# A change to a kernel

A Trainium2 kernel in raw Bass. Each change is traced through the code before it is run; then its result is given, and at the end why.

## The inputs

From the reference program:

~~~python
D_MODEL = 1024
BATCH = 1
SEQ = 512
DEPTH = 2
GRID_W = 64
CTX_LEN = 256
N_MIXERS = 2
N_GLA_LAYERS = (DEPTH + 1) // 2
N_MLA_LAYERS = DEPTH // 2
EPS = 1e-6
GLA_HEADS = 4
GLA_DK = D_MODEL // 2 // GLA_HEADS
GLA_DV = D_MODEL // GLA_HEADS
GLA_GATE_RANK = 16
GLA_GATE_NORMALIZER = 16.0
GLA_CHUNK = 64
GLA_IN = 2 * GLA_HEADS * GLA_DK + 2 * GLA_HEADS * GLA_DV
MLA_HEADS = 8
MLA_NOPE = 128
MLA_ROPE = 64
MLA_QK = MLA_NOPE + MLA_ROPE
MLA_V = 128
MLA_Q_RANK = 384
MLA_KV_RANK = 256
MLA_DOWN = MLA_Q_RANK + MLA_KV_RANK + MLA_ROPE
ROPE_THETA = 10000.0
ROPE_FREQS = MLA_ROPE // 4
Q_BLOCK = 128
D_FF = 2816
CONV_W = 3
HEAD_DIM = 64
SWA_Q_HEADS = 8
SWA_KV_HEADS = 2
WINDOW = 128
BLOCK = 128
DIFF_HEADS = 4
DIFF_QK_DIM = 64
DIFF_V_DIM = 2 * DIFF_QK_DIM
D_FF_2 = ((8 * D_MODEL // 3 + 127) // 128) * 128
CONV_WIDTH = 3
NEG = -1e30
SWA_Q = SWA_Q_HEADS * HEAD_DIM
SWA_KV = SWA_KV_HEADS * HEAD_DIM
DIFF_Q = DIFF_HEADS * 2 * DIFF_QK_DIM
DIFF_V = DIFF_HEADS * DIFF_V_DIM
def setup_inputs(seed=0):
    out = dict(first_inputs(seed))
    for name, value in second_inputs(seed + 1).items():
        if name != "x":
            out[name + "_2"] = value
    return out
def setup_inputs(seed=0):
    import zlib
    import numpy as np
    out = dict(_drawn_inputs(seed))
    spreads = {}
    factors = {'gla_gate_b': 4.126,
     'gla_out_norm': 4.358,
     'mla_q_lora_norm': 8.0,
     'mla_kv_lora_norm': 3.168,
     'mla_q_norm': 8.0,
     'mla_k_norm': 8.0,
     'ffn_conv_b': 3.029,
     'qn_a_2': 8.0,
     'kn_a_2': 8.0,
     'sink_2': 8.0,
     'qn_b_2': 5.516,
     'kn_b_2': 5.922,
     'lk2_2': 4.175,
     'subln_2': 3.916,
     'g_ffn_2': 3.25,
     'conv_b_2': 4.673}
    for name, (base, spread) in spreads.items():
        noise = np.random.default_rng([zlib.crc32(name.encode()), seed]).standard_normal(out[name].shape)
        drawn = base * np.exp(spread * noise) if base else spread * noise
        out[name] = __import__('jax').numpy.asarray(drawn.astype(out[name].dtype))
    for name, factor in factors.items():
        out[name] = (out[name] * factor).astype(out[name].dtype)
    return out
~~~

## The kernel

This version passes the check below. Parts that the changes do not touch are left out, as marked.

~~~python
from contextlib import ExitStack
import numpy as np
import concourse.bass as bass
from concourse import mybir
F32 = mybir.dt.float32
F32R = mybir.dt.float32r
I32 = mybir.dt.int32
ALU = mybir.AluOpType
ACT = mybir.ActivationFunctionType
AX = mybir.AxisListType
P = 128
D = 1024
DT = D // P
NX, NC_ = 512, 256
NT = NX + NC_
SEG_X, SEG_C = (0, NX), (NX, NT)
# ... lines 17 to 22 stand in the diff
FH = FT // 2
CHUNK = 64
GH = 4
# ... lines 26 to 29 left out
ARENA = 32768
# ... lines 31 to 34 left out
FFN_T = (33, 135)
PACKED = ((0, 25), (93, 136), (195, 229), (289, 323))
LN_EXP_SET = 6
# ... lines 38 to 77 left out
def wait(eng, point):
    if point is not None:
        eng.wait_ge(*point)
class Counts:
    def __init__(self, sems):
        self.sems, self.n, self.passed = sems, {k: 0 for k in sems}, []
    def at(self, name, lag=0, on=None):
        v = self.n[name] - lag
        return (self.sems[on or name], v) if v > 0 else None
    def next(self, name, by=1):
        self.n[name] += by
        return self.at(name)
    def out(self, name, by=1):
        self.n[name] += by
        self.passed = [*self.passed[-1:], self.at(name)]
        return self.sems[name], by
# ... lines 94 to 110 left out
    for half in range(2):
# ... lines 112 to 130 left out
        for part in range(2):
# ... lines 132 to 205 left out
    def normed(dst, gain, dmas=1):
        return dict(kind="norm", k=8, dmas=dmas, segs=ONLY_X, half=True, dim=64, gain=gain, dst=dst, rope=dst)
    def turned(dst, pitch):
        return dict(kind="turn", k=8, dmas=1, segs=ONLY_X, dst=dst, pitch=pitch)
# ... lines 210 to 215 left out
def build(nc, A, out):
    ctx = ExitStack()
    with ctx:
# ... lines 219 to 224 left out
        AR = sb("arena_r", [P, ARENA], F32R)
        WL = sb("w_lo", [P, RING], F32R)
        WH = sb("w_hi", [P, RING], F32R)
        X = sb("X", [P, DT, NT])
        T = sb("temps", [P, 6, NT])
        SQSUM = sb("square_sum", [P, NT])
        CF = sb("fixed_constants", [P, C_FIX])
        CP = sb("phase_constants", [P, PC])
        MOD = sb("modulation", [P, 2 * 48 * 2])
        GAIN = sb("norm_gains", [P, 64])
        CS = sb("silu_c", [P, 2 * DT + 30])
        ADA_IN = sb("modulation_weights", [P, 1024])
        ST = sb("row_stats", [P, 64])
# ... lines 238 to 245 left out
        def v_(name, i=0, n=1):
            return VT[:, col[name] + i:col[name] + i + n]
# ... lines 248 to 250 left out
        START = [0]
# ... lines 252 to 263 left out
        PS = ctx.enter_context(nc.psum_tensor("psum", [P, 8, 512], F32))
        PSF = PS[:, :, :].rearrange("p b n -> p (b n)")
        HALF = NT // 2
        def seg_n(s):
            return s[1] - s[0]
        def pair(q):
            return PSF[:, q * 1024 + 128:q * 1024 + 128 + NT]
        def flat(q):
            return PSF[:, q * 1024:q * 1024 + NT]
        def pieces(segs):
            if segs is SHIFTED:
                return ((0, HALF), (HALF, HALF + 2))
            if segs is SHIFTED_X:
                return ((0, NX // 2), (NX // 2, NX // 2 + 2))
            return ((0, HALF), (HALF, HALF)) if segs is ALL else ((0, NX),)
# ... lines 279 to 284 stand in the diff
            if segs is ALL:
                return pair((t + upper) % slots)
            if slots == 4:
                return PS[:, upper + t % 4, :]
            return PS[:, (upper + 2 * (t - upper)) % 4, :] if upper else PS[:, 2 * (t % 2), :]
        def raw(t):
# ... lines 291 to 297 left out
        def r_(start, size):
            return AR[:, start:start + size]
        def hi_of(nt):
            return lambda k, a=0, n=None: r_(k * nt + a, n or nt)
        def lo_of(nt):
            return lambda k, a=0, n=None: r_(8 * nt + k * nt + a, n or nt)
# ... lines 304 to 309 left out
        MIX_BLOCKS, FFN_BLOCKS, FFN_LEAD = 32, 48, 4
        C_ROWS, MIX0 = (28672, 29216), 24576
        def ada_block(b):
            if b < MIX_BLOCKS:
                return f_(MIX0 + b % 4 * 1024, 1024)
# ... lines 315 to 327 stand in the diff
        def halves(ap):
            return ap.rearrange("p (a b) -> p a b", a=2)
        RS = X[:, 0:2, NX:NT]
        SCALED = [ADA_IN[:, 0:NX], ADA_IN[:, NX:2 * NX]]
        QA0, KA0, VA0, QB0, KB0, VB0, PT2, E2 = 8192, 10240, 10752, 11264, 13312, 15360, 17408, 19456
        names = """setup_dma x_in0 x_in1 x_in2 x_in3 x_in4 x_in5 x_in6 x_in7 pc_dma w_in0 w_in1 w_in2 w_in3 w_in4 w_in5 ada_in0 ada_in1 ada_in2 ada_in3 ada_in4 ada_in5 ada_in6 ada_in7 rows_in rows_silu block_in0 block_in1 block_in2 block_in3 late_in0 late_in1 out_dma w2_dma
            vt_in ready act_own dve_own w_hi w_lo lin_done free_a free_v
# ... lines 335 to 341 stand in the diff
        def conv_col(kind, l, tap, part, half, i):
            if kind == 1:
                return v_("conv_w", l * 132 + tap * 44 + part * FT + half * FH + i)
# ... lines 345 to 376 left out
        LATENTS = ((3, NX, LC0, 384, CNQ0), (2, NT, LC0 + 3 * NX, 256, CN0), (1, NT, LC0 + 3 * NX + 2 * NT, 64, None))
        E1 = [T[:, 2 + n, :] for n in range(4)]
        KV_ROOT, KPE_ROOT, KPE_SQ = (f_(a, NT) for a in (6144, 9216, 8448))
# ... lines 380 to 394 left out
        BAND = 9
        def band_step(n):
# ... lines 397 to 405 stand in the diff
        @block.sync
        def _(sp):
            C = Counts(sems)
            def load(t):
                if FREED[t] > 0:
                    sp.wait_ge(sems["lin_done"], FREED[t])
                src = weights[START[t]:START[t + 1]].rearrange("(p n) -> p n", p=P)
                sp.dma_start(raw(t), src).then_inc(*C.out(f"w_in{t % N_IN}", 16))
            sp.dma_start(VT[:, :], A["vectors"]).then_inc(*C.out("vt_in", 16))
            xt = A["xt"].rearrange("p (k n) -> p k n", n=NT)
            for k in range(DT):
                sp.dma_start(X[:, k, :], xt[:, k, :]).then_inc(*C.out(f"x_in{k}", 16))
# ... lines 418 to 451 left out
                    sp.wait_ge(sems["rope_made"], MLA_ROPES)
# ... lines 453 to 459 left out
        def _(pool):
            C = Counts(sems)
            pool.dma_start(CF[:, :], const[:, 0:C_FIX]).then_inc(*C.out("setup_dma", 16))
            def swap_rows(to, dst, landed):
                for row in range(2):
                    pool.dma_start(to[row:P:2, :], AF[1 - row:P:2, dst:dst + NX]).then_inc(*C.out(landed, 16))
            def swap(dst, made, turned):
                pool.wait_ge(sems["tail_made"], made)
                if turned >= 2:
                    pool.wait_ge(sems["rope_made"], turned)
                swap_rows(ROTATED[turned % 2], dst, f"rot_in{turned % 2}")
            pool.wait_ge(sems["kpe_made"], 1)
# ... lines 472 to 482 left out
        @block.tensor
        def _(pe):
# ... lines 485 to 496 stand in the diff
                    if ready is not None:
                        pe.wait_ge(*ready(k))
                    c = slice(k * P, (k + 1) * P)
                    for t in tiles:
                        if inside is not None and k == 0:
                            pe.wait_ge(sems["w_lo"], t + 1)
                        for a, (w, x) in enumerate(((w_hi(t), hi), (w_hi(t), lo), (w_lo(t), hi))):
                            for s, m in pieces(segs):
                                last = mm(lin_at(t, segs, slots, upper)[:, s:s + m], w[:, c], x(k, s, m),
# ... lines 506 to 511 stand in the diff
                        between(k)
            def progress(name, n):
                base = C.n[name]
                C.n[name] += n
                return lambda k: (sems[name], base + k + 1)
            def norm_sum(segs, at=None):
                dst = at if at is not None else pair(C.n["lin_done"] % 4) if segs is ALL else PS[:, 4, :]
                pe.wait_ge(*C.next("sq_added", 6))
                for s, n in pieces(segs):
                    mm(dst[:, s:s + n], ones, SQSUM[:, s:s + n], start=True, stop=False)
                pe.wait_ge(*C.next("res_sq", 8))
                for s, n in pieces(segs):
                    last = mm(dst[:, s:s + n], ones, T[:, 5, s:s + n], start=False, stop=True)
                last.then_inc(*C.out("sum_done"))
# ... lines 526 to 607 left out
                def at(d, t):
                    return PS[:, d, t * P:(t + 1) * P] if t < 4 else PS[:, 2, d * 256 + (t - 4) * P:d * 256 + (t - 3) * P]
# ... lines 610 to 666 left out
            def residual(segs, hi, lo, ready=None, first=1, upper=0, between=None, inside=None):
                linear(first, segs, hi, lo, "free_v", 4, ready, between, upper, inside)
                for _ in range(first, 8):
                    linear(1, segs, hi, lo, "free_v", 4, upper=upper)
            pe.wait_ge(*C.at("o_taken"))
            residual(ALL, lambda k, a, n: r_(y_tile(k // 2, k % 2) + a, n), lambda k, a, n: r_(r_tile(k // 2, k % 2) + a, n),
                     yr, 2, 3, between=last_head)
            raw_hi = lambda k, a, n: r_(RAW0 + k * NX + a, n)
# ... lines 675 to 691 stand in the diff
                def __init__(self):
                    self.n = 0
                def stage2(self, spec, behind):
                    par = self.n % 2
                    self.n += 1
                    pe.wait_ge(*C.at("free_a", lag=behind))
                    wait(pe, C.at("tail_sum", lag=1, on="tail_made"))
# ... lines 699 to 707 left out
                    last.then_inc(*C.out("tail_sum"))
            def pipeline(specs, lin):
                tail = Tail()
                for n in range(len(specs) + 1):
                    if n < len(specs):
# ... lines 713 to 722 stand in the diff
                if m == 2:
                    pe.wait_ge(*C.next("kpe_squared"))
                    pe.wait_ge(sems["rs_made"], ROOTS_AHEAD + 1)
                else:
                    pe.wait_ge(*C.next("lat_sum"))
                segs = ONLY_X if m == 0 else ALL
                dst = PS[:, 4, :] if m == 0 else pair(2)
                src = KPE_SQ if m == 2 else SQSUM
                for s, n in pieces(segs):
                    last = mm(dst[:, s:s + n], blk if m == 2 else ones, src[:, s:s + n], start=True, stop=True)
                last.then_inc(*C.out("sum_done"))
# ... lines 734 to 753 left out
                    pe.wait_ge(sems["rs_made"], ROOTS_AHEAD + 2)
            pipeline(specs, lin)
            pe.wait_ge(*C.at("tail_sum", on="tail_made"))
            pe.wait_ge(sems["rope_made"], MLA_ROPES)
# ... lines 758 to 824 left out
                        pe.wait_ge(sems["tail_rs"], normed + sum(s["kind"] == "norm" for s in specs[:n + 1]))
                    else:
                        pe.wait_ge(sems["tail_made"], tails + n + 1)
# ... lines 828 to 843 left out
                        pe.wait_ge(sems["rope_made"], turns + 5)
                        pe.wait_ge(sems["tail_made"], tails + 6)
# ... lines 846 to 883 left out
                        pe.wait_ge(sems["rope_made"], turns + 10 + j)
# ... lines 885 to 982 left out
        def _(act):
            C = Counts(sems)
            eps = CF[:, C_LAM + 5:C_LAM + 6]
            def step(out_, in_, func, signal, after=None, **kw):
                wait(act, after or C.before_last())
                act.activation(out_, in_, func, **kw).then_inc(*C.out(signal))
            def load_set(which):
                act.add_instruction(mybir.InstLoadActFuncSet(name=nc.get_next_instruction_name(), act_func_set_id=which))
            def inverse_root(dst, src, dim, signal):
                step(dst, src, ACT.Ln, "act_own", scale=1.0 / dim, bias=eps)
                step(dst, dst, ACT.Exp, signal, after=C.at("act_own"), scale=-0.5)
            def split_to(last):
                while C.n["w_hi"] <= min(last, N_TILES - 1):
                    t = C.n["w_hi"]
                    act.wait_ge(sems[f"w_in{t % N_IN}"], 16 * (t // N_IN + 1))
                    step(w_hi(t), raw(t), ACT.Copy, "w_hi")
# ... lines 999 to 1005 left out
            def norm(segs, shift, dim=D, splits=((2, 2),)):
                t, nt = C.n["lin_done"], width(segs)
                load_set(LN_EXP_SET)
                act.wait_ge(*C.next("sum_done"))
                inverse_root(T[:, 2, 0:nt], pair(t % 4) if segs is ALL else PS[:, 4, :], dim, "rs_made")
                for after, n in splits:
                    if after < 0:
                        split_to(t + n)
                for k in range(DT):
                    act.wait_ge(*C.next("t_made"))
                    for s in segs:
                        step(r_(k * nt + s[0], seg_n(s)), T[:, (0, 1, 3)[k % 3], s[0]:s[1]], ACT.Identity,
                             "h_hi" if s is segs[-1] else "act_own", bias=shift(k, s))
# ... lines 1019 to 1053 stand in the diff
            def square(m, x, nt, added, ready):
                wait(act, ready)
                if m >= 3:
                    act.wait_ge(sems["sq_added"], added + m - 2)
                step(T[:, 4 + m % 2, 0:nt] if m else SQSUM[:, 0:nt], x, ACT.Square, "res_sq")
            def ffn_up(kind, l, half, segs):
                nt = width(segs)
                for i in range(FH):
                    raw = kind == 2
                    for part in range(2):
                        t = ahead()
# ... lines 1065 to 1075 stand in the diff
                    if kind == 1 or raw:
                        act.wait_ge(*C.next("prod_made"))
                    if kind == 2:
                        act.wait_ge(*C.next("free_v"))
# ... lines 1080 to 1086 stand in the diff
                for half in range(2):
                    ffn_up(kind, l, half, segs)
                    residual(segs, half == 1 and not last, gain if half == 1 else None)
# ... lines 1090 to 1098 left out
            def mod_shift(l, kind):
                base = l * 96 + (0 if kind == 0 else 24) * 2
                return lambda k, s: MOD[:, base + 2 * k + (0 if s is SEG_X else 1):base + 2 * k + (0 if s is SEG_X else 1) + 1]
# ... lines 1102 to 1170 left out
                    step(r_(y_tile(h, v), NT), GATED[v], ACT.Copy, "h_hi")
            def taken(h):
                act.wait_ge(*C.next("o_done"))
                for n in range(2):
                    step(T[:, 4 + n, :], PSF[:, n * NT:(n + 1) * NT], ACT.Copy, "o_taken")
            def normed(h):
# ... lines 1177 to 1182 left out
                for t in range(NTT):
                    step(normed_piece(t), normed_piece(t), ACT.Identity, "on_made", after=C.at("act_own") if t == 0 else None,
                         scale=ST[:, 8 + t:9 + t])
            keys_turned(0)
            for h in range(GH):
# ... lines 1188 to 1192 left out
                taken(h)
                if h + 1 < GH:
# ... lines 1195 to 1202 stand in the diff
                    if n < len(specs):
                        par, sp_ = n % 2, specs[n]
                        t = ahead()
                        act.wait_ge(*C.at("lin_done"))
                        wait(act, C.at("tail_sum", on="tail_made"))
                        src, nt = lin_at(t, sp_["segs"], slots), width(sp_["segs"])
# ... lines 1209 to 1213 left out
                    if n >= 1:
                        par, sp_ = (n - 1) % 2, specs[n - 1]
                        C.n["tail_sum"] += 1
                        if sp_["kind"] == "norm":
                            act.wait_ge(*C.at("tail_sum"))
                            nt = width(sp_["segs"])
                            src = pair(2 + par) if sp_["segs"] is ALL else PS[:, 4 + 2 * par, :]
# ... lines 1221 to 1265 left out
            def exps(n):
                b = n % 2
                act.wait_ge(*C.next("nm_made"))
                step(E1[n % 4], flat(2 + b), ACT.Exp, "e_made", scale=SC,
                     bias=ST[:, 16 * b + 1:16 * b + 2], accum_out=ST[:, 16 * b + 2:16 * b + 3])
# ... lines 1271 to 1276 left out
            for p in range(18):
                for s in (2 * p, 2 * p + 1):
                    if s < 32:
                        exps(s)
                    if 2 <= s < 34:
# ... lines 1282 to 1289 stand in the diff
                factor()
                act.wait_ge(*C.next("lam_sum"))
# ... lines 1292 to 1294 left out
                def squared(n):
                    act.wait_ge(*C.next("raw_scaled"))
                    if n >= 2:
                        act.wait_ge(sems["tail_sum"], summed + n - 1)
                    step(T[:, n % 2, 0:NX], T[:, 2 + n % 2, 0:NX], ACT.Square if specs[n]["kind"] == "norm" else ACT.Copy, "free_a")
                def tail_root(n):
                    if specs[n]["kind"] != "norm":
                        return
                    act.wait_ge(sems["tail_sum"], summed + n + 1)
                    if n >= 2:
                        act.wait_ge(sems["tail_made"], tails + n - 1)
# ... lines 1306 to 1357 left out
                def taken(j):
                    act.wait_ge(*C.next("pv_done"))
                    if j == 3:
                        step(T[:, 1, 0:NX], PS[:, 2, :], ACT.Square, "od_made")
                    step(T[:, 0, 0:NX], PS[:, 2, :], ACT.Copy, "act_own")
                    if j < 3:
                        step(T[:, 1, 0:NX], PS[:, 2, :], ACT.Square, "od_made")
                def rooted(j):
                    act.wait_ge(*C.next("sum_done"))
                    inverse_root(T[:, 2, 0:NX], PS[:, 0 if j == 3 else 2, :], P, "sub_rs")
                def outputs(j):
                    act.wait_ge(*C.next("t_made"))
# ... lines 1370 to 1381 left out
                    if n > 4 and n % 4 == 3:
                        outputs(n // 4 - 1)
# ... lines 1384 to 1391 stand in the diff
            def step(op, signal, *args, after=None, **kw):
                wait(dve, after or C.before_last())
                op(*args, **kw).then_inc(*C.out(signal))
            tt, stt, ts, cp = dve.tensor_tensor, dve.scalar_tensor_tensor, dve.tensor_scalar, dve.tensor_copy
            def split_to(last):
                while C.n["w_lo"] <= min(last, N_TILES - 1):
                    t = C.n["w_lo"]
                    dve.wait_ge(sems["w_hi"], t + 1)
                    step(tt, "w_lo", w_lo(t), raw(t), w_hi(t).bitcast(F32), ALU.subtract)
            def ahead():
                t = C.n["lin_done"]
# ... lines 1403 to 1440 stand in the diff
                    dve.wait_ge(*C.next("res_sq"))
                step(tt, "sq_added", SQSUM[:, 0:nt], SQSUM[:, 0:nt], T[:, 4 + m % 2, 0:nt], ALU.add, after=C.at("sq_added"))
            def modulation(b):
                rows, late = vector_rows(b), b >= MIX_BLOCKS
# ... lines 1445 to 1447 left out
                for s in (1, 0) if rows < 64 else (0,):
                    dst = ada_block(b) if s == 0 else scratch.rearrange("p a n -> p (a n)")[:, 0:1024]
                    step(dve.tensor_tensor_reduce, "dve_own" if s else "mod_made", dst, ada_block(b), f_(C_ROWS[late] + s * 1024, 1024),
                         1.0, v_("b_ada", rows), ALU.mult, ALU.add, MOD[:, 2 * rows + s:2 * rows + s + 1])
            def late_modulation(t):
# ... lines 1453 to 1465 stand in the diff
                    dve.wait_ge(*C.at("lin_done"))
                    for s in segs:
# ... lines 1468 to 1482 stand in the diff
                marks = []
                for s in segs:
# ... lines 1485 to 1493 left out
            def ffn_up(kind, l, half, segs):
                nt = width(segs)
                for i in range(FH):
                    raw = kind == 2
# ... lines 1498 to 1504 stand in the diff
                            step(tt, "raw_scaled", halves(src), halves(lin_at(t, segs, 4)), RS, ALU.mult)
                        if kind == 1 or part == 0:
                            dve.wait_ge(*C.next("u_made"))
                            conv(kind, l, half, i, part, segs, src)
                        else:
                            dve.wait_ge(*C.at("lin_done"))
# ... lines 1511 to 1517 left out
                    dve.wait_ge(*C.next("act_hi"))
                    step(tt, "act_ready", r_(ACT0 + FH * nt + i * nt, nt), T[:, 3, 0:nt], r_(ACT0 + i * nt, nt).bitcast(F32),
# ... lines 1520 to 1526 stand in the diff
                    ffn_up(kind, l, half, segs)
                    if half == 1 and segs is ALL:
                        gains(1, 0)
                        gains(1, 1)
                    residual(segs, gate, half == 1 and not last, 0, next_gain if half == 1 else None)
# ... lines 1532 to 1537 left out
            def rows(k):
# ... lines 1539 to 1558 left out
            def mod_gain(l, kd):
                def g(k, s):
                    a = ((l * 2 + kd) * 2 + (0 if s is SEG_X else 1)) * 8 + k
                    return GAIN[:, a:a + 1]
                return g
            def mod_col(l, tile):
                def g(m, s):
                    a = 2 * m + (l * 96 + 2 * tile + (0 if s is SEG_X else 1))
                    return MOD[:, a:a + 1]
                return g
# ... lines 1569 to 1619 left out
                step(tt, "dve_own", tile_decay(h), chunk[:, :, 0::2], chunk[:, :, 1::2], ALU.mult)
# ... lines 1621 to 1686 left out
                    step(tt, "h_done", r_(r_tile(h, v), NT), GATED[v], r_(y_tile(h, v), NT).bitcast(F32), ALU.subtract)
# ... lines 1688 to 1691 left out
            dve.wait_ge(sems["lin_done"], 25)
# ... lines 1693 to 1697 left out
            for h in range(GH):
# ... lines 1699 to 1714 left out
                    decayed(h + 1)
                if h:
# ... lines 1717 to 1724 stand in the diff
                step(tt, "dve_own", SQSUM[:, 0:NX], KPE_TURNED if key else ROTATED[r], CP[:, PC_SIN:PC_SIN + NX], ALU.mult)
                step(tt, "dve_own", f_(dst, NX), f_(dst, NX), CP[:, PC_COS:PC_COS + NX], ALU.mult)
                step(tt, "rope_made", f_(dst, NX), f_(dst, NX), SQSUM[:, 0:NX], ALU.add, after=C.at("dve_own"))
            def pipeline(specs, latents):
                for n in range(len(specs) + 1):
# ... lines 1730 to 1732 left out
                    if 1 <= n <= len(specs):
# ... lines 1734 to 1736 left out
                        if s_["kind"] == "norm":
                            dve.wait_ge(*C.next("tail_rs"))
                            step(stt, "tail_made", f_(s_["dst"], nt), T[:, 2 + par, 0:nt], v_(s_["gain"]), T[:, 4 + par, 0:nt],
                                 ALU.mult, ALU.mult)
                        else:
                            dve.wait_ge(*C.at("tail_sum"))
# ... lines 1743 to 1747 left out
            def taken(m):
                t = C.n["lin_done"] - 1
                src = lin_at(t, SHIFTED_X if m < 3 else SHIFTED, 2)
                dve.wait_ge(*C.at("lin_done"))
                step(cp, "dve_own", down_shift(m), src[:, NX:NX + 2])
                to = down_latent(m)
                step(tt, "down_taken" if m < 3 else "dve_own", halves(to[:, 0:NX]), halves(src[:, 0:NX]), DOWN_RS[:, 0:2], ALU.mult)
                if m >= 3:
                    step(tt, "down_taken", to[:, NX:NT], src[:, NX + 2:WIDE], DOWN_RS[:, 2], ALU.mult)
# ... lines 1757 to 1814 left out
            for p in range(18):
# ... lines 1816 to 1821 left out
                if p < 16:
                    probs(2 * p)
# ... lines 1824 to 1831 stand in the diff
            for l in range(2):
                for c in range(2):
                    step(tt, "lam_in" if c else "dve_own", ST[:, 32 + c:33 + c], v_(f"lq{c + 1}", l), v_(f"lk{c + 1}", l), ALU.mult)
                t0 = ahead()
                dve.wait_ge(*C.next("rs_made"))
# ... lines 1837 to 1869 left out
                    dve.wait_ge(sems["lin_done"], t0 + n + 1)
# ... lines 1871 to 1879 left out
                        dve.wait_ge(sems["tail_sum"], tails + n + 1)
# ... lines 1881 to 1933 left out
                for n in range(16):
# ... lines 1935 to 1940 left out
                    else:
                        dve.wait_ge(*C.at("lin_done"))
# ... lines 1943 to 1947 left out
                        low(n // 4 - 2)
                low(2)
# ... lines 1950 to 1957 stand in the diff
          "lq2_2 lk2_2 subln_2 w_out_2 g_ffn_2 w_up_2 conv_w_2 conv_b_2 w_down_2").split()
def kernel(**inputs):
# ... lines 1960 to 1971 left out
~~~

## The check

Each version is built for the chip and then run in the instruction-level simulator with its race detector on. The run must end, and the outputs must be finite and agree with the reference within bounds. A version can fail by a data race, a semaphore race, a deadlock, NaN or inf, wrong values, a read of memory that it has not written, or a refusal by the build. The simulator fills memory that was never written with NaN and refuses most reads of bytes that still belong to an earlier tile. The race detector takes semaphore waits and drains, with what follows from them, as order. Queue order serves between TensorE's matmuls and transposes, except in the row-tile case below; on another engine it does not order a compute instruction's write after an earlier compute instruction's read, whatever the distance. It also counts as data races, when nothing orders them, two engines on one PSUM bank and 32-partition quadrant, reads included; two matmuls from different row tiles of one tiling mode into one bank and quadrant; and two Pool instructions in which different Q7 cores both read or both write the same 16 partitions, the cores being counted from each operand's start partition. A wait on an engine's compute instruction covers its earlier compute instructions. Most reads of SBUF or PSUM bytes last written under another tensor's name are refused, padding included.

## Change 1, to the kernel above

~~~diff
--- before.py
+++ after.py
@@ -17,6 +17,7 @@
 ALL, ONLY_X = (SEG_X, SEG_C), (SEG_X,)
 WIDE = NT + 2
 SHIFTED, SHIFTED_X = ((0, WIDE),), ((0, NX + 2),)
+FIRST_RAW = 3
 EPS = 1e-6
 FF = 2816
 FT = FF // P
@@ -279,6 +280,8 @@
         def width(segs):
             return NT if segs is ALL else NX
         def lin_at(t, segs, slots, upper=0):
+            if segs in (SHIFTED, SHIFTED_X) and slots == 4:
+                return raw_tile(ALL if segs is SHIFTED else ONLY_X, t - FFN_T[segs is SHIFTED_X])
             if segs is SHIFTED or segs is SHIFTED_X:
                 a = t % slots * 1024 + (128 if segs is SHIFTED else 256)
                 return PSF[:, a:a + segs[0][1]]
@@ -315,13 +318,35 @@
             return ADA_IN[:, :] if b % 2 else f_(C_ROWS[1] + 2048, 1024)
         V0, W0, QK0, R0, W2_0, Z1_0 = 18432, 0, 12288, 24576, 30720, 31744
         ACT0 = 12320
-        def down_row(k, lo, s=None):
-            a = (8 * lo + k) * WIDE
-            if s is None:
-                return AR[:, a:a + WIDE]
-            return r_(a, NX) if s is SEG_X else r_(a + NX + 2, NT - NX)
-        def down_shifts(lo):
-            return AR[:, 8 * lo * WIDE:8 * (lo + 1) * WIDE].rearrange("p (k n) -> p k n", n=WIDE)[:, :, NX:NX + 2]
+        def raw_rows(at, c_at, shift_at, mod, gain):
+            return dict(part=lambda k, lo, s: r_(at(k, lo) + (0 if s is SEG_X else c_at), seg_n(s)),
+                        row=lambda k, lo: lambda a, n: r_(at(k, lo) + a, n),
+                        shift=lambda k, lo: r_(at(k, lo) + shift_at, 2),
+                        mod=lambda k: MOD[:, mod + 2 * k:mod + 2 * k + 2],
+                        gain=lambda k, s: GAIN[:, (2 * gain + (s is SEG_C)) * 8 + k:(2 * gain + (s is SEG_C)) * 8 + k + 1])
+        RAW1 = 23616
+        DOWN_ROWS = raw_rows(lambda k, lo: (8 * lo + k) * WIDE, NX + 2, NX, 96, 2)
+        UP_ROWS = {ALL: raw_rows(lambda k, lo: 18432 + (2 * k + lo) * WIDE if k < 3 else (8 * lo + k) * WIDE, NX, NT, 48, 1),
+                   ONLY_X: raw_rows(lambda k, lo: RAW1 + (8 * lo + k) * (NX + 2), None, NX, 144, 3)}
+        def later_rows(gain):
+            return dict(part=lambda k, lo, s: r_(RAW0 + 8 * lo * NX + k * NX, NX), shift=None, gain=lambda k, s: gain(k))
+        def raw_of(rows, lo):
+            return lambda k, a, n: rows["row"](k, lo)(a, n)
+        def wide_of(lo):
+            return lambda k, a=0, n=NT: r_((8 * lo + k) * WIDE + a, n)
+        def raw_sum(segs):
+            return pair(0) if segs is ALL else PS[:, 7, :]
+        def raw_tile(segs, j):
+            if segs is ALL:
+                a = (FFN_T[0] + j) % 4 * 1024 + 128
+                return PSF[:, a:a + WIDE]
+            return PSF[:, j * 1024 + 256:j * 1024 + 258 + NX]
+        def raw_taken_to(segs, j):
+            return (T[:, 4], T[:, 5], SQSUM)[j][:, 0:width(segs)]
+        def raw_shift(j):
+            return ST[:, 48 + 2 * j:50 + 2 * j]
+        def up_at(t, segs):
+            return lin_at(t, segs, 4, 4 if segs is ONLY_X and t < FFN_T[1] + 60 else 0)
         CN0, LC0, QN0, QR0, MK0, MV0, KPE0, PT0 = 3072, 12320, 12288, 10240, 16384, 22528, 28672, 29440
         CNQ0 = PT0
         RAW0 = 24576
@@ -335,7 +360,7 @@
             tr_done cs_made ada_done ada_turned rows_made mod_made res_sq sq_added sum_done rs_made t_made h_hi h_done
             vt_done z_shared z_done z_taken l_made b_made exps_made ends_made ks_made lk_made qk_made q2_made kt_done kt_made sc_done mt_made
             state_done upd o_done o_taken sq_made on_made ot_done gated u_made silu_made prod_made act_hi act_ready
-            tail_sum tail_rs tail_made rot_in0 rot_in1 kpe_in rope_made down_taken shift_hi lat_sq lat_sum kpe_squared cn_done kpe_made
+            tail_sum tail_rs tail_made rot_in0 rot_in1 kpe_in rope_made down_taken up_taken row_used lat_sq lat_sum kpe_squared cn_done kpe_made
             nm_made e_made p_made tp_done pt_made pv_done y_hi y_done od_made
             lam_in lam_sum lam_exp sub_rs zero_made raw_hi raw_done raw_scaled dve_gate""".split()
         sems = {n: ctx.enter_context(nc.semaphore(n)) for n in names}
@@ -397,9 +422,6 @@
             return 2 * (n - BAND) if BAND <= n < 18 else None
         def window(q):
             return max(0, q - 1), min(3, q + 1) - max(0, q - 1) + 1
-        def down_gain(k, s):
-            a = (2 * 2 + (0 if s is SEG_X else 1)) * 8 + k
-            return GAIN[:, a:a + 1]
         block = ctx.enter_context(nc.Block())
         const, weights = A["const"], A["weights"]
         NFIX = [C_FIX + i * PC for i in range(4)]
@@ -485,12 +507,12 @@
             C = Counts(sems)
             ident, ones, blk = CF[:, C_ID:C_ID + P], CF[:, C_ONE:C_ONE + P], CF[:, C_BLK:C_BLK + P]
             mm = pe.matmul
-            def linear(n, segs, hi, lo, free, slots, ready=None, between=None, upper=0, inside=None):
+            def linear(n, segs, hi, lo, free, slots, ready=None, between=None, upper=0, inside=None, freed=None, used=None):
                 tiles = range(C.n["lin_done"], C.n["lin_done"] + n)
                 for t in tiles:
                     if inside is None:
                         pe.wait_ge(sems["w_lo"], t + 1)
-                    wait(pe, C.at(free, lag=slots - 1))
+                    wait(pe, C.at(free, lag=slots - 1) if freed is None else freed or None)
                     C.n[free] += 1
                 n_k = ROWS[tiles[0]]
                 for k in range(n_k):
@@ -506,6 +528,8 @@
                                           start=(k == 0 and a == 0), stop=(k == n_k - 1 and a == 2))
                         if k == n_k - 1:
                             last.then_inc(*C.out("lin_done"))
+                        elif used is not None and k >= 3:
+                            last.then_inc(*C.out(used))
                         if inside is not None:
                             inside(k, t)
                     if between is not None:
@@ -675,17 +699,26 @@
             raw_lo = lambda k, a, n: r_(RAW0 + 8 * NX + k * NX + a, n)
             def ffn(segs, raw=False):
                 nt = width(segs)
-                hi, lo = (raw_hi, raw_lo) if raw else (hi_of(nt), lo_of(nt))
+                hi, lo = (raw_hi, raw_lo) if raw else (wide_of(0), wide_of(1)) if segs is ALL else (hi_of(nt), lo_of(nt))
                 a_hi = lambda k, a, n: r_(ACT0 + k * nt + a, n)
                 a_lo = lambda k, a, n: r_(ACT0 + FH * nt + k * nt + a, n)
+                upper = 4 if segs is ONLY_X and not raw else 0
                 if raw:
                     linear(1, segs, hi, lo, "free_v", 4, progress("raw_done", 8), between=lambda k: norm_sum(segs) if k == 6 else None)
                 else:
-                    norm_sum(segs)
-                    linear(2, segs, hi, lo, "free_v", 4, progress("h_done", 8))
+                    shifted, rows = SHIFTED if segs is ALL else SHIFTED_X, UP_ROWS[segs]
+                    linear(1, shifted, raw_of(rows, 0), raw_of(rows, 1), "free_v", 4, progress("raw_done", 8),
+                           between=lambda k: norm_sum(segs, raw_sum(segs)) if k == 6 else None)
+                    linear(1, shifted, raw_of(rows, 0), raw_of(rows, 1), "free_v", 4)
+                    linear(1, shifted, raw_of(rows, 0), raw_of(rows, 1), "free_v", 4, used="row_used" if segs is ALL else None)
+                    base = C.n["up_taken"]
+                    C.n["up_taken"] += FIRST_RAW
+                    for n, count in enumerate((0, 1, 2, 3) if segs is ALL else (0, 0, 3, 3)):
+                        freed = (sems["up_taken"], base + count) if count else ()
+                        linear(1, segs, hi, lo, "free_v", 4, progress("h_done", 8) if n == 0 else None, upper=upper, freed=freed)
                 for half in range(2):
-                    for m in range((1 if raw else 2) * (half == 0), 2 * FH):
-                        linear(1, segs, hi, lo, "free_v", 4)
+                    for m in range((1 if raw else FIRST_RAW + 4) * (half == 0), 2 * FH):
+                        linear(1, segs, hi, lo, "free_v", 4, upper=upper)
                     residual(segs, a_hi, a_lo, progress("act_ready", FH))
             ffn(ALL)
             class Tail:
@@ -713,10 +746,7 @@
                         lin(n, specs[n])
                     if n >= 1:
                         tail.stage2(specs[n - 1], int(n < len(specs)))
-            def wide_hi(k, a, n):
-                return down_row(k, 0)[:, a:a + n]
-            def wide_lo(k, a, n):
-                return down_row(k, 1)[:, a:a + n]
+            wide_hi, wide_lo = raw_of(DOWN_ROWS, 0), raw_of(DOWN_ROWS, 1)
             linear(1, SHIFTED_X, wide_hi, wide_lo, "down_taken", 2, progress("raw_done", 8),
                    between=lambda k: norm_sum(ALL, pair(2)) if k == 6 else None)
             def latent_sum(m):
@@ -1019,35 +1049,52 @@
                     for after, n in splits:
                         if after == k:
                             split_to(t + n)
+            def up_norm(segs, shift):
+                t, nt = C.n["lin_done"], width(segs)
+                load_set(LN_EXP_SET)
+                split_to(t + 2)
+                act.wait_ge(*C.next("sum_done"))
+                inverse_root(T[:, 2, 0:nt], raw_sum(segs), D, "rs_made")
+                for k in range(DT):
+                    act.wait_ge(*C.next("t_made"))
+                    if segs is ALL and k >= 3:
+                        if k < 7:
+                            act.wait_ge(*C.next("row_used"))
+                        else:
+                            act.wait_ge(sems["lin_done"], t + FIRST_RAW)
+                    for s in segs:
+                        to = wide_of(0)(k, s[0], seg_n(s)) if segs is ALL else hi_of(NX)(k, s[0], seg_n(s))
+                        step(to, T[:, (0, 1, 3)[k % 3], s[0]:s[1]], ACT.Identity,
+                             "h_hi" if s is segs[-1] else "act_own", bias=shift(k, s))
+                    if k in (2, 7):
+                        split_to(t + (3 if k == 2 else 4))
             def factor():
                 load_set(LN_EXP_SET)
                 act.wait_ge(*C.next("sum_done"))
                 inverse_root(RS, halves(PS[:, 4, :]), D, "rs_made")
-            def raw_high(m, segs, gain):
-                if segs is ONLY_X:
-                    step(r_(RAW0 + m * NX, NX), X[:, m, 0:NX], ACT.Identity, "raw_hi", scale=gain(m), bias=v_("zero"))
-                    return
-                for s in ALL:
-                    step(down_row(m, 0, s), X[:, m, s[0]:s[1]], ACT.Identity, "raw_hi" if s is SEG_C else "act_own", scale=gain(m, s), bias=v_("zero"))
-                if m == 0:
-                    step(down_shifts(0), MOD[:, 96:112].rearrange("p (k s) -> p k s", s=2), ACT.Copy, "shift_hi")
-            def residual(segs, squares, gain=None):
+            def raw_high(m, segs, rows):
+                for s in segs:
+                    step(rows["part"](m, 0, s), X[:, m, s[0]:s[1]], ACT.Identity,
+                         "act_own" if rows["shift"] or s is not segs[-1] else "raw_hi", scale=rows["gain"](m, s), bias=v_("zero"))
+                if rows["shift"]:
+                    step(rows["shift"](m, 0), rows["mod"](m), ACT.Copy, "raw_hi")
+            def residual(segs, squares, rows=None):
                 nt, added = width(segs), C.n["sq_added"]
                 for m in range(8):
-                    rows_first = gain is not None and m == 7
-                    if rows_first:
+                    last_rows = rows is not None and m == 7
+                    if last_rows:
                         C.n["lin_done"] += 1
                     else:
                         ahead()
                     C.n["free_v"] += 1
-                    if rows_first:
+                    if last_rows:
                         wait(act, C.at("free_v"))
-                        raw_high(m, segs, gain)
+                        raw_high(m, segs, rows)
                     if squares:
                         square(m, X[:, m, 0:nt], nt, added, C.at("free_v"))
-                    if gain is not None and not rows_first:
-                        raw_high(m, segs, gain)
-                    if rows_first:
+                    if rows is not None and not last_rows:
+                        raw_high(m, segs, rows)
+                    if last_rows:
                         split_to(C.n["lin_done"] + 1)
                 if squares:
                     C.n["sq_added"] += 6
@@ -1065,11 +1112,22 @@
                         if t == FFN_T[0] + 3:
                             silu_rows(1)
                         if kind == 1 or part == 0:
+                            src = SCALED[i % 2] if raw else up_at(t, segs)
                             if raw:
                                 act.wait_ge(*C.next("raw_scaled"))
+                            elif half == 0 and 2 * i + part < FIRST_RAW:
+                                src = raw_taken_to(segs, 2 * i + part)
+                                act.wait_ge(*C.next("up_taken"))
+                                if i == part == 0:
+                                    act.wait_ge(sems["h_done"], (3 if segs is ALL else 4) * DT)
+                                for s in segs:
+                                    of = raw_shift(2 * i + part)
+                                    step(src[:, s[0]:s[1]], src[:, s[0]:s[1]], ACT.Identity, "act_own",
+                                         bias=of[:, 1:2] if s is SEG_C else of[:, 0:1])
                             else:
                                 act.wait_ge(*C.at("lin_done"))
-                            step(T[:, part, 0:nt], SCALED[i % 2] if raw else lin_at(t, segs, 4), ACT.Identity, "u_made",
+                            step(T[:, part, 0:nt], src, ACT.Identity, "u_made",
+                                 after=C.at("act_own") if half == 0 and 2 * i + part < FIRST_RAW and kind == 1 else None,
                                  scale=conv_col(kind, l, 1, part, half, i), bias=bias_col(kind, l, part, half, i))
                     act.wait_ge(*C.next("free_v", 2 if kind == 1 else 1))
                     step(T[:, 2, 0:nt], T[:, 1 if kind == 1 else 0, 0:nt], ACT.Silu, "silu_made")
@@ -1080,7 +1138,7 @@
                     step(r_(ACT0 + i * nt, nt), T[:, 3, 0:nt], ACT.Copy, "act_hi")
             def ffn(kind, l, segs, shift, last=False, gain=None):
                 if kind == 1:
-                    norm(segs, shift)
+                    up_norm(segs, shift)
                 else:
                     factor()
                 load_set(SILU_SET)
@@ -1195,8 +1253,8 @@
                     keys_turned(h + 1)
                 normed(h)
             high(GH - 1)
-            residual(ALL, True)
-            ffn(1, 0, ALL, mod_shift(0, 1), gain=down_gain)
+            residual(ALL, True, UP_ROWS[ALL])
+            ffn(1, 0, ALL, mod_shift(0, 1), gain=DOWN_ROWS)
             def pipeline(specs, slots, latents):
                 for n in range(len(specs) + 1):
                     latents(n)
@@ -1282,8 +1340,8 @@
                         turned(s - 2)
                     if p > 4 and p % 4 == 1:
                         outputs(2 * (p // 4 - 1) + s % 2)
-            residual(ONLY_X, True)
-            ffn(1, 1, ONLY_X, mod_shift(1, 1), gain=lambda m: v_("g_attn", m))
+            residual(ONLY_X, True, UP_ROWS[ONLY_X])
+            ffn(1, 1, ONLY_X, mod_shift(1, 1), gain=later_rows(lambda m: v_("g_attn", m)))
             specs = second_specs(QA0, KA0, VA0, QB0, KB0, VB0)
             SC = 0.125
             for l in range(2):
@@ -1384,8 +1442,8 @@
                 taken(3)
                 rooted(3)
                 outputs(3)
-                residual(ONLY_X, True, lambda m: v_("g_ffn", l * 8 + m))
-                ffn(2, l, ONLY_X, None, last=l == 1, gain=None if l else lambda m: v_("g_attn", 8 + m))
+                residual(ONLY_X, True, later_rows(lambda m: v_("g_ffn", l * 8 + m)))
+                ffn(2, l, ONLY_X, None, last=l == 1, gain=None if l else later_rows(lambda m: v_("g_attn", 8 + m)))
         @block.vector
         def _(dve):
             C = Counts(sems)
@@ -1403,38 +1461,43 @@
                 C.n["lin_done"] += 1
                 split_to(t + 2)
                 return t
-            def norm(segs, gain, shift):
+            def up_norm(segs, gain, shift):
                 t, nt = C.n["lin_done"], width(segs)
                 wait(dve, C.at("dve_own"))
+                split_to(t + 2)
                 dve.wait_ge(*C.next("rs_made"))
                 def scaled(k):
                     for s in segs:
                         step(stt, "t_made" if s is segs[-1] else "dve_own", T[:, (0, 1, 3)[k % 3], s[0]:s[1]], X[:, k, s[0]:s[1]],
                              gain(k, s), T[:, 2, s[0]:s[1]], ALU.mult, ALU.mult)
+                def taken(j):
+                    src = raw_tile(segs, j)
+                    dve.wait_ge(sems["lin_done"], t + j + 1)
+                    step(cp, "dve_own", raw_shift(j), src[:, nt:nt + 2])
+                    step(tt, "up_taken", halves(raw_taken_to(segs, j)), halves(src[:, 0:nt]), halves(T[:, 2, 0:nt]), ALU.mult)
                 scaled(0)
                 for k in range(DT):
                     if k + 1 < DT:
                         scaled(k + 1)
                     dve.wait_ge(*C.next("h_hi"))
                     for s in segs:
-                        step(stt, "h_done" if s is segs[-1] else "dve_own", r_(8 * nt + k * nt + s[0], seg_n(s)),
-                             T[:, (0, 1, 3)[k % 3], s[0]:s[1]], shift(k, s), r_(k * nt + s[0], seg_n(s)).bitcast(F32),
-                             ALU.add, ALU.subtract)
+                        hi, lo = [wide_of(n)(k, s[0], seg_n(s)) if segs is ALL else (hi_of, lo_of)[n](NX)(k, s[0], seg_n(s)) for n in range(2)]
+                        step(stt, "h_done" if s is segs[-1] else "dve_own", lo,
+                             T[:, (0, 1, 3)[k % 3], s[0]:s[1]], shift(k, s), hi.bitcast(F32), ALU.add, ALU.subtract)
+                    if k == 2:
+                        taken(0)
+                        split_to(t + 3)
                     if k == 3:
-                        split_to(t + 2)
-            def raw_low(m, gain, segs=ONLY_X):
+                        taken(1)
+                taken(2)
+                split_to(t + 4)
+            def raw_low(m, rows, segs):
                 dve.wait_ge(*C.next("raw_hi"))
-                if segs is ALL:
-                    if m == 0:
-                        dve.wait_ge(*C.next("shift_hi"))
-                        step(tt, "dve_own", down_shifts(1), MOD[:, 96:112].rearrange("p (k s) -> p k s", s=2), down_shifts(0).bitcast(F32),
-                             ALU.subtract)
-                    for s in ALL:
-                        step(stt, "raw_done" if s is SEG_C else "dve_own", down_row(m, 1, s), X[:, m, s[0]:s[1]], gain(m, s),
-                             down_row(m, 0, s).bitcast(F32), ALU.mult, ALU.subtract)
-                    return
-                step(stt, "raw_done", r_(RAW0 + 8 * NX + m * NX, NX), X[:, m, 0:NX], gain(m), r_(RAW0 + m * NX, NX).bitcast(F32),
-                     ALU.mult, ALU.subtract)
+                for s in segs:
+                    step(stt, "dve_own" if rows["shift"] or s is not segs[-1] else "raw_done", rows["part"](m, 1, s), X[:, m, s[0]:s[1]],
+                         rows["gain"](m, s), rows["part"](m, 0, s).bitcast(F32), ALU.mult, ALU.subtract)
+                if rows["shift"]:
+                    step(tt, "raw_done", rows["shift"](m, 1), rows["mod"](m), rows["shift"](m, 0).bitcast(F32), ALU.subtract)
             def add_square(m, nt):
                 dve.wait_ge(*C.next("res_sq"))
                 if m == 1:
@@ -1453,13 +1516,13 @@
                 b = t - FFN_T[0] - FFN_LEAD
                 if 0 <= b < FFN_BLOCKS:
                     modulation(MIX_BLOCKS + b)
-            def residual(segs, gate, squares, upper=0, gain=None):
+            def residual(segs, gate, squares, upper=0, rows=None):
                 nt = width(segs)
                 for m in range(8):
                     late_modulation(C.n["lin_done"])
-                    rows_first = gain is not None and m == 7
+                    last_rows = rows is not None and m == 7
                     t = C.n["lin_done"]
-                    if rows_first:
+                    if last_rows:
                         C.n["lin_done"] += 1
                     else:
                         ahead()
@@ -1468,15 +1531,15 @@
                         x = X[:, m, s[0]:s[1]]
                         step(stt, "free_v" if s is segs[-1] else "dve_own", x, lin_at(t, segs, 4, upper)[:, s[0]:s[1]], gate(m, s), x,
                              ALU.mult, ALU.add)
-                    if rows_first:
-                        raw_low(6, gain, segs)
-                        raw_low(7, gain, segs)
+                    if last_rows:
+                        raw_low(6, rows, segs)
+                        raw_low(7, rows, segs)
                     if squares and m >= 2:
                         add_square(m - 1, nt)
-                    if rows_first:
+                    if last_rows:
                         split_to(t + 2)
-                    elif gain is not None and m:
-                        raw_low(m - 1, gain, segs)
+                    elif rows is not None and m:
+                        raw_low(m - 1, rows, segs)
                 if squares:
                     C.n["res_sq"] += 1
             def conv(kind, l, half, i, part, segs, src):
@@ -1498,7 +1561,8 @@
                     for part in range(2):
                         late_modulation(C.n["lin_done"])
                         t = ahead()
-                        src = lin_at(t, segs, 4)
+                        first_raw = kind == 1 and half == 0 and 2 * i + part < FIRST_RAW
+                        src = raw_taken_to(segs, 2 * i + part) if first_raw else up_at(t, segs)
                         if raw and part == 0:
                             dve.wait_ge(*C.at("lin_done"))
                             src = SCALED[i % 2]
@@ -1520,7 +1584,7 @@
                          ALU.subtract)
             def ffn(kind, l, segs, gain, shift, gate, last=False, next_gain=None):
                 if kind == 1:
-                    norm(segs, gain, shift)
+                    up_norm(segs, gain, shift)
                 else:
                     dve.wait_ge(*C.next("rs_made"))
                 for half in range(2):
@@ -1717,8 +1781,8 @@
                     low(h - 1)
             gated(GH - 1)
             low(GH - 1)
-            residual(ALL, mod_col(0, 16), True, 3)
-            ffn(1, 0, ALL, mod_gain(0, 1), mod_col(0, 24), mod_col(0, 40), next_gain=down_gain)
+            residual(ALL, mod_col(0, 16), True, 3, UP_ROWS[ALL])
+            ffn(1, 0, ALL, mod_gain(0, 1), mod_col(0, 24), mod_col(0, 40), next_gain=DOWN_ROWS)
             def rotate(dst, key=False):
                 r = (C.n["rope_made"] - 1) % 2
                 dve.wait_ge(*C.next("kpe_in" if key else f"rot_in{r}", 32))
@@ -1824,8 +1888,8 @@
                     probs(2 * p + 1)
                 if ended is not None:
                     low(ended + 1)
-            residual(ONLY_X, mod_col(1, 16), True, 4)
-            ffn(1, 1, ONLY_X, mod_gain(1, 1), mod_col(1, 24), mod_col(1, 40), next_gain=lambda m: v_("g_attn", m))
+            residual(ONLY_X, mod_col(1, 16), True, 4, UP_ROWS[ONLY_X])
+            ffn(1, 1, ONLY_X, mod_gain(1, 1), mod_col(1, 24), mod_col(1, 40), next_gain=later_rows(lambda m: v_("g_attn", m)))
             specs = second_specs(QA0, KA0, VA0, QB0, KB0, VB0)
             one = lambda m, s: G1S[:, 0:1]
             dve.wait_ge(*C.next("pc_dma", 16))
@@ -1950,8 +2014,8 @@
                 split_to(C.n["lin_done"] + 2)
                 scaled_out()
                 low(3)
-                residual(ONLY_X, one, True, 4, lambda m: v_("g_ffn", l * 8 + m))
-                ffn(2, l, ONLY_X, None, None, one, last=l == 1, next_gain=None if l else lambda m: v_("g_attn", 8 + m))
+                residual(ONLY_X, one, True, 4, later_rows(lambda m: v_("g_ffn", l * 8 + m)))
+                ffn(2, l, ONLY_X, None, None, one, last=l == 1, next_gain=None if l else later_rows(lambda m: v_("g_attn", 8 + m)))
 INPUTS = ("x c ctx c_ctx w_ada b_ada norm_mix norm_ffn gla_w_in gla_gate_w1 gla_gate_w2 gla_gate_b gla_out_norm "
           "gla_w_out mla_w_down mla_q_lora_norm mla_kv_lora_norm mla_w_uq mla_w_ukv mla_q_norm mla_k_norm mla_w_out "
           "ffn_w_up ffn_conv_w ffn_conv_b ffn_w_down g_attn_2 w_in_2 qn_a_2 kn_a_2 sink_2 qn_b_2 kn_b_2 lq1_2 lk1_2 "
~~~

### Trace

1. Hunks in order.
- `FIRST_RAW = 3`.
- `lin_at`: a shifted run with `slots == 4` goes to `raw_tile`.
- `raw_rows`, `UP_ROWS`, `DOWN_ROWS`, `later_rows`, `raw_tile`, `raw_taken_to` (T4, T5, SQSUM), `raw_shift` (ST 48..53), `up_at`.
- Semaphores: `shift_hi` goes; `up_taken` and `row_used` come.
- `linear`: new `freed` and `used`.
- PE `ffn`: three raw tiles, then four tiles with explicit frees; `upper=4` for ONLY_X.
- ACT and DVE: `up_norm`, `raw_high`, `raw_low`, `residual`, and `ffn_up` reading the taken buffers.
- Both mixer residuals now write raw rows.

2. Arena, ALL. Row width is 770. Rows k<3 stand at 18432 + (2k+lo)·770, ending at 18432 + 6·770 = 23052. Rows k>=3 stand at (8·lo+k)·770: hi 2310..6160, lo 8470..12320. `wide_of` covers 0..12320 and ACT0 is 12320, so they abut. `y_tile` and `r_tile`, which the residual's matmuls still read, are defined in left-out lines. Constants place V0 at 18432, QK0 at 12288 and R0 at 24576. If y uses QK0, only lo row 7 (11550..12320) crosses it; that row is written after `raw_high(7)` has waited for the eighth `free_v`, so the residual has finished. No printed line contradicts this.

3. Arena, ONLY_X. RAW1 = 23616 + 16·514 = 31840 < 32768. The act rows end at 12320 + 22·512 = 23584. `hi_of(NX)` and `lo_of(NX)` end at 8192. No overlap. Act lo for ALL starts at 20768, over raw rows 1 and 2, but its first write comes after DVE's `taken(2)`, which waits for all three raw tiles.

4. Columns. UP ALL: x at 0, c at 512, shifts at 768. `mod(k)` gives (x, c); MOD base 48 equals `mod_shift(0,1)`, and 144 equals `mod_shift(1,1)`. GAIN index (2·1+s)·8+k equals `mod_gain(0,1)`; gain 3 matches layer 1; DOWN has 96 and 2. `later_rows` has `shift=None`, so `mod` is never looked up. ACT's reads of GAIN and MOD follow a `free_v` wait, which covers earlier DVE work. Whether `gains(0,1)` runs before the residual lies in omitted lines.

5. `raw_done`. With a shift, every part signals `dve_own` and the shift step signals `raw_done`, so one per row and eight per residual. PE's `progress("raw_done", 8)` runs in the same sequence: ffn 0, down, ffn 1, later. `raw_hi` likewise.

6. PSUM for ALL. Mixer tiles 25..32 use pair((t+3)%4), so tile 30 is in pair 1, 31 in pair 2, 32 in pair 3. Raw tile 33 is at 1·1024+128, also pair 1. Its `free_v` wait with lag 3 covers only tile 29, in pair 0. Can PE overwrite pair 1 while DVE reads tile 30? PE first waits `w_lo` for 34. DVE splits tile 33 in `ahead()` for t=31, after the tile 30 `free_v` step, and a wait covers the engine's earlier instructions. That orders it. Tile 34 (pair 2) is split after residual tile 32, so 31 is freed; tile 35 (pair 3) is split in `up_norm`. The norm sum uses pair 0, freed by tile 29. Pieces (0,384) and (384,386) meet at a bank edge, inside the one-bank limit the Trainium skill gives for a matmul.

7. PSUM for ONLY_X. Raw tiles take banks 0-1, 2-3, 4-5, the sum bank 7. The residual used 4+t%4; its tile 131 was in bank 7 and is freed before row 6 is made. Pieces 256 and 258 meet at a bank edge. Tiles 138..141 then use banks 6, 7, 4, 5. Counts (0,0,3,3): 6 and 7 follow `h_done`, hence `rs_made`; 4 and 5 wait for all three `up_taken`. DVE and ACT use `up_at`, with upper 4 while t < 195; 135+60 = 195 (22+8+22+8 tiles). The down residual remains at upper 0 on both sides.

8. Frees for ALL. Tile 36 goes to pair 0 with `freed=()`, which becomes None; its `h_done` wait covers ACT's read of the sum. Tiles 37, 38, 39 use pairs 1, 2, 3 and wait for `up_taken` base+1, +2, +3. Base is 0, then 3. `free_v` still counts the raw tiles, as `conv` runs for each; tile 40 then waits for the free of tile 36.

9. Overwritten rows. ACT writes h into row 3 over raw row 3. `row_used` is incremented at k = 3, 4, 5, 6 of the third raw tile; k=7 takes the `lin_done` branch. ACT takes four `row_used` and then waits `lin_done` 36. Matmuls complete in order, so the earlier raw tiles have read the row too. DVE's lo write follows `h_hi`. Rows 0..2 were moved aside, so they need no wait.

10. Deadlock. Tile 35 needs `w_lo` 36; both engines call `split_to(35)` before waiting for the sum. Old code also split 35 before tile 33 could finish, so that load fits. Splits of 36 and 37 need at most progress of the raw tiles, which need nothing from the norm loop. `taken(0)` at k=2 waits `lin_done` 34; `taken(1)` 35; `taken(2)` 36. All are reachable. In the residual, square(7) waits for `added + 5`, which `add_square(5)` supplies in trip 6.

11. Taken buffers. T5 and SQSUM are read by the norm sum, which precedes `rs_made`; DVE writes them afterwards. The multiply has one PSUM input. ACT then adds the shift in place after `up_taken`, and the scaled step waits on `act_own`. Is T0 still in use by the norm's lo step? ACT waits `h_done` 3·8 or 4·8: input norm, GLA lows, ffn 0, ffn 1 give 24 and 32, if omitted MLA lines add none. Modulation scratch may be T, but it starts at t = 37, past raw tiles 33..35.

12. Names. DVE `norm` is removed; printed calls all use `up_norm`. ACT `norm` stays. A call from an omitted DVE line cannot be excluded. ST 48..53 is named in no other printed line; the definition of `down_shift` is left out.

13. Forecast: a pass. The riskiest access is raw tile 33 on pair 1, closed by `pe.wait_ge(sems["w_lo"], t + 1)`. In-place rows are closed by `act.wait_ge(*C.next("row_used"))`. Remaining doubt is the hidden placement of `y_tile` and `r_tile`; a fault there would be a race.

Verdict before the run: it passes the check (chance of passing: 77 in 100).

### Result

The version read memory that it had not written, or went out of bounds.

~~~text
RuntimeError: Attempt to read data for sbuf tensor modulation (id: 16) accessed memory that's partially uninitialized
~~~

## Trying a fix

The message names `modulation`, which is `MOD`, and says part of the bytes read were never written; it names no instruction. `modulation` fills column `2 * rows + 1` only when `rows < 64`. The new `UP_ROWS[ONLY_X]` has base 144, rows 72 to 79. Its `mod` slices columns 144+2k and 145+2k, so the copy to `rows["shift"](m, 0)` reads an unwritten context column beside the written x column. Bases 48 and 96 stand for rows 24 to 31 and 48 to 55, both below 64. A repair must keep the x shift first and give the two-column run a written second value. Step 2 takes columns 144+2k and 146+2k; ACT uses only `of[:, 0:1]` for `SEG_X`. Computing the context column instead would rest on a scratch buffer defined in left-out lines.

~~~diff
--- before.py
+++ after.py
@@ -323,5 +323,5 @@
                         row=lambda k, lo: lambda a, n: r_(at(k, lo) + a, n),
                         shift=lambda k, lo: r_(at(k, lo) + shift_at, 2),
-                        mod=lambda k: MOD[:, mod + 2 * k:mod + 2 * k + 2],
+                        mod=lambda k: MOD[:, mod + 2 * k:mod + 2 * k + 4:2] if c_at is None else MOD[:, mod + 2 * k:mod + 2 * k + 2],
                         gain=lambda k, s: GAIN[:, (2 * gain + (s is SEG_C)) * 8 + k:(2 * gain + (s is SEG_C)) * 8 + k + 1])
         RAW1 = 23616
~~~

For ONLY_X the pairs now run from columns 144 and 146 to 158 and 160, all x columns. Late modulation likely fills these by tile 84, before the layer 1 residual. ACT's `free_v` waits order them. The second product goes to `raw_shift` and is never a bias for x, so it only has to be finite. The run keeps its width of two. The remaining risk is a fault in the later raw tiles, which the stop may have hidden. Chance of passing: 82 in 100.

The patched version passed the check.

The run confirms that the strided pair reads only written columns and that the ONLY_X results stay within bounds; the patched version was not run on a chip. It ends the read of unwritten bytes, adds no wait and keeps the raw rows whole. The program's outputs do not depend on the replaced column, so the patch satisfies the check and does not mend a result that a chip would get wrong. The second product column now comes from the next x column and is still unused. The order of late modulation, marked likely in the forecast, rests on left-out lines. No other printed base needs mending.

## Why change 1 failed

For most reads, every column of the slice that an instruction reads must have a writer, even one whose product is later ignored. The rule comes from the check, which refuses most reads of memory that was never written. Before the change `mod_shift` took a single column, the x one for ONLY_X, and the rows for `DOWN_ROWS`, which were read in pairs, had both columns written.

Each moving column yields its own output column, so on a chip (not run) stale bytes would not reach a result. Only the checker objects.

The trace in hindsight. Step 4 went wrong: "`mod(k)` gives (x, c); MOD base 48 equals `mod_shift(0,1)`, and 144 equals `mod_shift(1,1)`." It matched base indices and assumed that both columns of each pair exist. `mod_shift` reads a single column, and for ONLY_X always the even one, so agreement of the base says nothing about the odd one.

The step also said "ACT's reads of GAIN and MOD follow a `free_v` wait", which is about order, not about whether a write exists. The printed `for s in (1, 0) if rows < 64 else (0,):` would have settled it. Step 11 mentioned modulation only as a user of scratch and did not read its destination.

Step 13's forecast of a pass was wrong, and it placed the remaining doubt in the layout of `y_tile` and `r_tile`; the patched version passed with that layout unchanged.

To carry over. When a change widens a read from one column to a pair, run the writer's loop for each index base used, and check that every column in the slice is stored, including one whose result is later ignored.
